# A change to a kernel

A Trainium2 kernel in Tile. Each change is traced through the code before it is run; then its result is given, and at the end why.

## The inputs

From the reference program:

~~~python
D_MODEL = 2048
BATCH = 1
SEQ = 512
DEPTH = 1
DEC_BATCH = 8
DEC_SEQ = 4
PAST_LEN = 2048
PAGE_SIZE = 128
HEAD_DIM = 128
MIX_WIDTH = D_MODEL
CONV_CH = D_MODEL // 4
ATTN_WIDTH = MIX_WIDTH - CONV_CH
N_ATTN_HEADS = ATTN_WIDTH // HEAD_DIM
DILATION_GROUPS = ((128, 1), (512, 4), (2048, 16))
HEADS_PER_GROUP = N_ATTN_HEADS // len(DILATION_GROUPS)
CONV_K = 31
FFN_HIDDEN = ((8 * D_MODEL + 2) // 3 + 255) // 256 * 256
ROPE_THETA = 10000.0
DEEPNORM_ALPHA = (2.0 * DEPTH) ** 0.25
DEEPNORM_BETA = (8.0 * DEPTH) ** -0.25
LN_EPS = 1e-5
Q_BLOCK = 128
ATTN_SCALE = HEAD_DIM ** -0.5
W_IN_COLS = 3 * ATTN_WIDTH + 2 * CONV_CH
SPLITS = (ATTN_WIDTH, 2 * ATTN_WIDTH, 3 * ATTN_WIDTH, 3 * ATTN_WIDTH + CONV_CH)
kernel_name = 'hymba_dilated_conformer_deepnorm_step'
_first_inputs = setup_inputs
_narrow_inputs = setup_inputs
~~~

The reference program's inputs, by name, type and shape:

~~~text
x_prompt: float32 [1, 512, 2048]
x_sample: float32 [8, 4, 2048]
cache_kv_w128: float32 [1, 8, 128, 2, 4, 128]
cache_kv_w512: float32 [1, 8, 512, 2, 4, 128]
cache_kv_w2048: float32 [1, 8, 2048, 2, 4, 128]
state_conv: float32 [1, 8, 30, 512]
w_in: float32 [1, 2048, 5632]
w_out: float32 [1, 2048, 2048]
conv_w: float32 [1, 31, 512]
conv_b: float32 [1, 512]
conv_ln_g: float32 [1, 512]
conv_ln_b: float32 [1, 512]
ln1_g: float32 [1, 2048]
ln1_b: float32 [1, 2048]
w_gate: float32 [1, 2048, 5632]
w_up: float32 [1, 2048, 5632]
w_down: float32 [1, 5632, 2048]
ln2_g: float32 [1, 2048]
ln2_b: float32 [1, 2048]
~~~

## The kernel

This version passes the check below. Parts that the changes do not touch are left out, as marked.

~~~python
from collections import deque
from contextlib import ExitStack
import concourse.bass as bass
import concourse.tile as tile
from concourse import mybir
from concourse._compat import with_exitstack
F32 = mybir.dt.float32
F32R = mybir.dt.float32r
ACTF = mybir.ActivationFunctionType
ALU = mybir.AluOpType
AXX = mybir.AxisListType.X
PSUM = bass.MemoryType.PSUM
DRAM = bass.MemoryType.DRAM
P = 128
NK = 16
NP = 512
NS = 32
T = NP + NS
H = T // 2
KS = 4
ALPHA = 2.0 ** 0.25
EPS = 1e-5
SCALE = 128.0 ** -0.5
TAPS = 31
CHUNKS = (4, 8, 8, 8, 8, 8)
HALVED = 4
NEG = -1e30
BUDGET = 2.1
FILL = (0.75, 0.45)
AHEAD = 3
class Job:
    def __init__(self, srcs, nk, rhs, start, cols, end, order=None, un=8, pre=None):
        self.srcs, self.nk, self.rhs, self.start, self.cols, self.end = srcs, nk, rhs, start, cols, end
        self.order = order or list(range(0, nk, KS))
        self.un, self.pre = un, pre or {}
FULL = (slice(0, H), slice(H, T))
@with_exitstack
def step_kernel(ctx: ExitStack, tc: tile.TileContext, I, O):
    nc = tc.nc
    pe, act, dve, pool, sp = nc.tensor, nc.scalar, nc.vector, nc.gpsimd, nc.sync
    cpool = ctx.enter_context(tc.tile_pool(name="cpool", bufs=1))
    main = ctx.enter_context(tc.tile_pool(name="main", bufs=1))
    wpool = ctx.enter_context(tc.tile_pool(name="wpool", bufs=1))
    dram = ctx.enter_context(tc.tile_pool(name="dram", bufs=1, space=DRAM))
    mm_ps = ctx.enter_context(tc.tile_pool(name="mm_ps", bufs=3, space=PSUM))
    sm_ps = ctx.enter_context(tc.tile_pool(name="sm_ps", bufs=2, space=PSUM))
    ctx.enter_context(tc.manual_schedule())
    xh = [main.tile([P, T], F32R, name=f"xh{k}") for k in range(NK)]
    xl = [main.tile([P, T], F32R, name=f"xl{k}") for k in range(NK)]
    mix = [main.tile([P, T], F32, name=f"mix{k}") for k in range(NK)]
    def mm_tile(name="mm"):
        return mm_ps.tile([P, 2, 512], F32, tag="mm", name=name)
    def sm_tile(name="sm"):
        return sm_ps.tile([P, 512], F32, tag="sm", name=name)
    def blocks4(ap):
        return ap.rearrange("p (a b) -> p a b", b=P)
    def halves(ap):
        return ap.rearrange("p (a b) -> p a b", a=2)
# ... lines 59 to 61 left out
    def advance(q):
        while q:
            try:
                return next(q[0]) or 0.0
            except StopIteration:
                q.popleft()
        return 0.0
    def wait(*flags):
        while not done.issuperset(flags):
            yield
    def later(n, f):
        timers.append([n, f])
# ... lines 74 to 95 left out
    def drain():
        while steps or chain or fill or aux or timers:
            tick()
    copies = []
    for g, (n, step) in enumerate(((128, 124), (512, 254), (2048, 292))):
        for b in range(8):
            for r in range(0, n - 4, step):
# ... lines 103 to 106 left out
    def copy_some(n):
        owed[0] += n
        while owed[0] >= owed[1] and copies:
            owed[0] -= owed[1]
            d, s = copies.pop()
            sp.dma_start(out=d, in_=s)
    jobs = []
    lo_engines = [pool]
    turn = [0]
    def split(raw, o):
        hi = wpool.tile([P, KS, P], F32R, tag="wh", name="wh", bufs=AHEAD + 3)
        lo = wpool.tile([P, KS, P], F32R, tag="wl", name="wl", bufs=AHEAD + 3)
        act.copy(out=hi, in_=raw[:, o:o + KS])
        def rest():
            e = lo_engines[turn[0] % len(lo_engines)]
            turn[0] += 1
            e.tensor_tensor(out=lo, in0=raw[:, o:o + KS], in1=hi.bitcast(F32), op=ALU.subtract)
        return hi, lo, rest
    def run():
        grans, units = [], []
        for job in jobs:
            seen = {}
            for i, k0 in enumerate(job.order):
                for n, src in enumerate(job.srcs):
                    u = k0 // job.un
                    if (n, u) not in seen:
                        lo = u * job.un
                        seen[n, u] = len(units)
                        units.append(src[:, lo:min(job.nk, lo + job.un)])
                    grans.append((job, i, n, k0, seen[n, u], k0 - u * job.un))
        raws, parts, rests = {}, {}, {}
        def load(u):
            if u < len(units) and u not in raws:
                raws[u] = wpool.tile([P, 8, P], F32, tag="raw", name="raw", bufs=4)
                sp.dma_start(out=raws[u][:, :units[u].shape[1]], in_=units[u])
        def ready(gi):
            if gi < len(grans) and gi not in parts:
                job, i, n, k0, u, o = grans[gi]
                load(u)
                *parts[gi], rests[gi] = split(raws[u], o)
                if gi + 1 == len(grans) or grans[gi + 1][4] != u:
                    for v in range(u + 1, u + 4):
                        load(v)
        width = 0
        out = None
        load(0)
        x_load(range(0, 4))
        load(1)
        x_load(range(4, 8))
        for gi, (job, i, n, k0, u, o) in enumerate(grans):
            if i == 0 and n == 0:
                out = job.start()
            here = i * len(job.srcs) + n
            for x in range(gi, gi + (AHEAD + 1 if gi >= 4 else 1)):
                ready(x)
                if x - 1 in rests:
                    rests.pop(x - 1)()
            if here in job.pre:
                job.pre[here]()
            if gi in rests:
                rests.pop(gi)()
            hi, lo = parts.pop(gi)
            ah, al = job.rhs
            for j in range(KS):
                for a, (w, x) in enumerate(((hi, ah), (hi, al), (lo, ah))):
                    for bank, cols in zip(out[n], job.cols):
                        pe.matmul(bank, lhsT=w[:, j, :], rhs=x[k0 + j][:, cols],
                                  start=(i == 0 and j == 0 and a == 0),
                                  stop=(i == len(job.order) - 1 and j == KS - 1 and a == 2))
            width += len(job.cols)
            if gi + 1 == len(grans) or grans[gi + 1][0] is not job:
                job.end(out)
            if width >= 2:
                width = 0
                tick()
            copy_some(len(job.cols))
    def full():
        t = mm_tile()
        return [[t[:, 0, :H], t[:, 1, :H]]]
    BLK = (0, 128, H - 128)
    class Norm:
        def __init__(self, pool_, tiles, half, size=4):
            self.tiles, self.o, self.ng, self.size = tiles, half * H, len(tiles) // size, size
            self.st = pool_.tile([P, 3, self.ng, 6], F32, tag="ln_st", name="ln_st", bufs=2)
            self.mv = pool_.tile([P, 3, 2], F32, tag="ln_mv", name="ln_mv", bufs=2)
            self.rs = pool_.tile([P, 3], F32, tag="ln_rs", name="ln_rs", bufs=2)
        def part(self, q):
            n = self.size
            if n == 1:
                ps = blocks4(sm_tile("ln_t"))
                for b, o in enumerate(BLK):
                    pe.transpose(ps[:, b], self.tiles[q][:, self.o + o:self.o + o + P], ident)
                for b in range(3):
                    dve.bn_stats(out=self.st[:, b, q, :], in_=ps[:, b])
                return
            for b, o in enumerate(BLK):
                ps = sm_tile("ln_t")
                for c in range(n):
                    pe.transpose(ps[:, c * P:(c + 1) * P], self.tiles[n * q + c][:, self.o + o:self.o + o + P], ident)
                dve.bn_stats(out=self.st[:, b, q, :], in_=ps)
                yield
        def finish(self):
            for b in range(3):
                dve.bn_aggr(out=self.mv[:, b, :], in_=self.st[:, b, :self.ng, :])
            act.activation(out=self.rs, in_=self.mv[:, :, 1], func=ACTF.Sqrt, bias=eps[:, 0:1], scale=1.0)
            dve.reciprocal(out=self.rs, in_=self.rs)
        def spread(self):
            bc = mm_tile("ln_bc")
            for b, o in enumerate(BLK):
                pe.matmul(bc[:, 0, o:o + P], lhsT=self.mv[:, b, 0:1].to_broadcast([P, P]), rhs=ident,
                          start=True, stop=True)
                pe.matmul(bc[:, 1, o:o + P], lhsT=self.rs[:, b:b + 1].to_broadcast([P, P]), rhs=ident,
                          start=True, stop=True)
            return bc[:, 0, :H], bc[:, 1, :H]
    pa = ExitStack()
    ap_ = pa.enter_context(tc.tile_pool(name="pa", bufs=1, reuse_waits="tile"))
    def hd(name):
        return ap_.tile([P, T], F32, tag="hd", name=name, bufs=4)
    def x_load(ks):
        for k in ks:
            sp.dma_start(out=mix[k], in_=I["xT"][k])
    def split_tiles(ks, cols, then=None):
        def f():
            if then:
                then()
            for k in ks:
                act.copy(out=xh[k][:, cols], in_=mix[k][:, cols])
                dve.tensor_tensor(out=xl[k][:, cols], in0=mix[k][:, cols], in1=xh[k][:, cols].bitcast(F32),
                                  op=ALU.subtract)
        return f
    ALL = slice(0, T)
    def ctile(name, shape, p=ap_):
        return p.tile(shape, F32, name="c_" + name)
    cname = {
# ... lines 241 to 244 left out
        "smask0": ctile("smask0", [P, 132]), "smask1": ctile("smask1", [P, 4]), "perm": ctile("perm", [P, P]),
        "ln1_g": ctile("ln1_g", [P, NK], cpool), "ln1_b": ctile("ln1_b", [P, NK], cpool),
        "ln2_g": ctile("ln2_g", [P, NK], cpool), "ln2_b": ctile("ln2_b", [P, NK], cpool),
    }
    def consts(names):
        for n in names:
            sp.dma_start(out=cname[n], in_=I[n])
    cw, cb, cg, cbb = (cname[n] for n in ("conv_w", "conv_b", "conv_ln_g", "conv_ln_b"))
    ident, cosT, sinT, perm = (cname[n] for n in ("ident", "cosT", "sinT", "perm"))
    m0, m2, sm0, sm1 = (cname[n] for n in ("mask0", "mask2", "smask0", "smask1"))
    l1g, l1b, l2g, l2b = (cname[n] for n in ("ln1_g", "ln1_b", "ln2_g", "ln2_b"))
    eps = cpool.tile([P, 1], F32, name="eps")
    ones = ap_.tile([P, 2], F32, name="ones")
    pool.memset(eps, EPS)
    pool.memset(ones, 1.0)
    act.copy(out=ones[:, 0:1], in_=eps)
    pool.memset(ones, 1.0)
    up, us = {}, {}
    def glu_start(c):
        u = ap_.tile([P, NP + 30 + 8 * 34], F32, tag="uh", name=f"uh{c}", bufs=2)
        up[c], us[c] = u[:, 0:NP + 30], u[:, NP + 30:].rearrange("p (b t) -> p b t", b=8)
        pool.memset(up[c][:, 0:30], 0.0)
        sp.dma_start(out=us[c][:, :, 0:30], in_=I["state_T"][:, c])
    def glu(c, ga, gg):
        sg = hd("sg")
        act.activation(out=sg[:, :H], in_=gg[0], func=ACTF.Sigmoid)
        act.activation(out=sg[:, H:], in_=gg[1], func=ACTF.Sigmoid)
        dve.tensor_tensor(out=up[c][:, 30:30 + H], in0=ga[0], in1=sg[:, :H], op=ALU.mult)
        dve.tensor_tensor(out=up[c][:, 30 + H:30 + NP], in0=ga[1][:, :NP - H], in1=sg[:, H:NP], op=ALU.mult)
        dve.tensor_tensor(out=us[c][:, :, 30:34],
                          in0=ga[1][:, NP - H:H].rearrange("p (b t) -> p b t", b=8),
                          in1=sg[:, NP:T].rearrange("p (b t) -> p b t", b=8), op=ALU.mult)
        def store():
            sp.dma_start(out=O["uT"][c][:, :NP], in_=up[c][:, 30:30 + NP])
            sp.dma_start(out=O["uT"][c][:, NP:].rearrange("p (b t) -> p b t", b=8), in_=us[c][:, :, 30:34])
        later(2, store)
        aux.append(conv(c))
        if c == 3:
            aux.append(conv_norm())
    def conv(c):
        z = mix[12 + c]
        zp, zs = z[:, :NP], z[:, NP:].rearrange("p (b t) -> p b t", b=8)
        for j in range(TAPS):
            w = cw[:, c, j:j + 1]
            ip, is_ = up[c][:, j:j + NP], us[c][:, :, j:j + 4]
            if j == 0:
                for o, i in ((zp, ip), (zs, is_)):
                    dve.tensor_scalar(out=o, in0=i, scalar1=w, scalar2=cb[:, c:c + 1], op0=ALU.mult, op1=ALU.add)
            else:
                for o, i in ((zp, ip), (zs, is_)):
                    dve.scalar_tensor_tensor(out=o, in0=i, scalar=w, in1=o, op0=ALU.mult, op1=ALU.add)
            yield 0.83
    def conv_norm():
        for half in range(2):
            n = Norm(ap_, mix[12:16], half)
            yield from n.part(0)
            n.finish()
            yield
            yield
            mu, rs = n.spread()
            yield
            for c in range(4):
                z = mix[12 + c][:, half * H:half * H + H]
                dve.tensor_tensor(out=z, in0=z, in1=mu, op=ALU.subtract)
                dve.tensor_tensor(out=z, in0=z, in1=rs, op=ALU.mult)
                act.activation(out=z, in_=z, func=ACTF.Silu, scale=cg[:, c:c + 1], bias=cbb[:, c:c + 1])
                yield 0.83
    WI = I["w_in"]
    X = (xh, xl)
    def two():
        return [full()[0], full()[0]]
    def first_consts():
        consts(["cosT", "sinT", "conv_w", "conv_b", "conv_ln_g", "conv_ln_b", "ident"])
        glu_start(0)
    pair = {}
    def gated(c):
        jobs.append(Job([WI[36 + c]], NK, X, full, FULL, lambda o: pair.update({c: o[0]})))
        jobs.append(Job([WI[40 + c]], NK, X, full, FULL, lambda o: glu(c, pair.pop(c), o[0]),
                        pre={0: lambda: glu_start(c)}))
    def per_group(tag, shape, bufs):
        made = {}
        def get(g):
            if g not in made:
                made[g] = ap_.tile(shape, F32, tag=tag, name=f"{tag}{g}", bufs=bufs)
            return made[g]
        return get
# ... lines 331 to 333 left out
    stp = [dram.tile([32, P], F32, name=f"stp{g}") for g in range(3)]
    sts = [dram.tile([2, P], F32, name=f"sts{g}") for g in range(3)]
    Qb = [dram.tile([P, P], F32, name=f"Qb{g}") for g in range(3)]
    Pb = [dram.tile([P, P], F32, name=f"Pb{g}") for g in range(3)]
    Pn = [dram.tile([P, 4], F32, name=f"Pn{g}") for g in range(3)]
    Ap = dram.tile([3, 16, P], F32, name="Ap")
    As = dram.tile([3, 16, 8], F32, name="As")
    def rope(t, out):
        sw = hd("sw")
        for i, c in enumerate(FULL):
            act.copy(out=sw[0:64, c], in_=t[i][64:128])
            act.copy(out=sw[64:128, c], in_=t[i][0:64])
            dve.tensor_tensor(out=out[:, c], in0=t[i], in1=cosT[:, c], op=ALU.mult)
        pool.tensor_tensor(out=sw, in0=sw, in1=sinT, op=ALU.mult)
        pool.tensor_tensor(out=out, in0=out, in1=sw, op=ALU.add)
    head = {}
    def q_end(g, h):
        def f(o):
            q = head["q", g, h] = mix[4 * g + h]
            rope(o[0], q)
            later(2, lambda: act.copy(out=qs(g)[:, h, :], in_=q[:, NP:]))
            if h == 3:
                chain.append(s_setup(g))
                fill.append(s_scores(g))
        return f
    def k_end(g, h):
        def f(o):
            k = head["k", g, h] = hd("k")
            rope(o[0], k)
            def rest():
                act.copy(out=ks(g)[:, h, :], in_=k[:, NP:])
                if h == 3:
                    done.add(("k", g))
                sp.dma_start(out=O["kT"][4 * g + h], in_=k)
            later(2, rest)
            steps.append(att_scores(g, h))
        return f
    def v_end(g, h):
        def f(o):
            v = head["v", g, h] = hd("v")
            for i, c in enumerate(FULL):
                act.copy(out=v[:, c], in_=o[0][i])
            def rest():
                act.copy(out=vs(g)[:, h, :], in_=v[:, NP:])
                sp.dma_start(out=O["vT"][4 * g + h], in_=v)
                if h == 3:
                    done.add(("v", g))
            later(1, rest)
            steps.append(att_values(g, h))
        return f
    def classes(ap, g):
        if g == 0:
            return ap[:, :NP].rearrange("p (n i) -> p n i", n=4)
        return ap[:, :NP].rearrange("p (i r) -> p r i", r=4)
    PT = {}
    def att_scores(g, h):
# ... lines 390 to 393 left out
        s = ap_.tile([P, 4, 2, P], F32, tag="S", name="S", bufs=1)
        st = stat(g)
        if g == 0:
            for n in range(4):
                lo = 1 if n == 0 else 0
                ps = blocks4(sm_tile("sc"))
                pe.matmul(ps[:, lo:2], lhsT=qc[:, n], rhs=kc[:, n - 1 + lo:n + 1], start=True, stop=True)
# ... lines 401 to 407 left out
            parts = [(n, a) for n in range(4) for a in range(2) if (n, a) != (0, 0)]
        else:
            ps = blocks4(sm_tile("sc"))
            for r in range(4):
                pe.matmul(ps[:, r], lhsT=qc[:, r], rhs=kc[:, r], start=True, stop=True)
            mask = m0[:, P:] if g == 1 else m2[:, :]
            sv = s.rearrange("p n a b -> p (n a) b")[:, 0:4]
            dve.tensor_tensor(out=sv, in0=ps, in1=mask.rearrange("p (a b) -> p a b", a=1).to_broadcast([P, 4, P]),
# ... lines 416 to 419 left out
        nb = ap_.tile([P, 4], F32, tag="nb", name="nb", bufs=2)
        dve.tensor_scalar(out=nb, in0=st[:, 0, h, :], scalar1=-SCALE, scalar2=None, op0=ALU.mult)
        yield
        for n in range(4):
            act.activation(out=rows[n], in_=rows[n], func=ACTF.Exp, bias=nb[:, n:n + 1], scale=SCALE,
                           accum_out=st[:, 1, h, n:n + 1])
        yield
        if g == 0:
            pt = ap_.tile([P, 8, P], F32, tag="PT", name="PT", bufs=1)
        else:
            pt = blocks4(mix[4 * g + h][:, :NP])
        for i0 in range(0, len(parts), 4):
            grp = parts[i0:i0 + 4]
            ps = blocks4(sm_tile("pt"))
            for i, (n, a) in enumerate(grp):
                pe.transpose(ps[:, i], s[:, n, a], ident)
            act.copy(out=pt[:, i0:i0 + len(grp)], in_=ps[:, :len(grp)])
        PT[g, h] = pt
        if h == 3:
            chain.appendleft(stat_out(g))
    def att_values(g, h):
        yield
        vc = classes(head.pop(("v", g, h)), g)
        ps = blocks4(sm_tile("vt"))
        for n in range(4):
            pe.transpose(ps[:, n], vc[:, n], ident)
        vn = ap_.tile([P, 4, P], F32, tag="vn", name="vn", bufs=1)
        act.copy(out=vn, in_=ps)
        yield
        pt = PT.pop((g, h))
        o = blocks4(sm_tile("pv"))
        for n in range(4):
            if g == 0 and n > 0:
                pe.matmul(o[:, n], lhsT=vn[:, n - 1], rhs=pt[:, 2 * n - 1], start=True, stop=False)
                pe.matmul(o[:, n], lhsT=vn[:, n], rhs=pt[:, 2 * n], start=False, stop=True)
            else:
                pe.matmul(o[:, n], lhsT=vn[:, n], rhs=pt[:, n], start=True, stop=True)
        act.copy(out=classes(mix[4 * g + h], g), in_=o)
        done.add(("pv", g, h))
    def stat_out(g):
        ps = sm_tile("st")
        pe.matmul(ps[:32, :P], lhsT=stat(g).rearrange("p s h n -> p (s h n)"), rhs=perm if g == 0 else ident,
                  start=True, stop=True)
        sb = ap_.tile([32, P], F32, tag="stsb", name="stsb", bufs=1)
        act.copy(out=sb, in_=ps[:32, :P])
        yield
        sp.dma_start(out=stp[g], in_=sb)
        done.add(("stat", g))
    def pair_rows(dr, b, tp):
        v = dr.rearrange("(h b t) e -> b h (t e)", h=4, b=8)[b][:, tp * 256:(tp + 1) * 256]
        return v.rearrange("(o h) x -> o h x", o=1).to_broadcast([P, 4, 256])
    def cached(g, i, load):
        b, tp = divmod(i, 2)
        if g == 0 and tp:
            return kept["c"]
        t = ap_.tile([P, 1024], F32, tag="sK", name="sK", bufs=3)
        load(t, b, tp)
        kept["c"] = t
        return t
    kept = {}
    def rows_of(dr, i):
        b, tp = divmod(i, 2)
        t = ap_.tile([P, 4, 2, P], F32, tag="sB", name="sB", bufs=3)
        sp.dma_start(out=t.rearrange("p h t e -> p h (t e)"), in_=pair_rows(dr, b, tp))
        return t
    def load_k(g):
        def f(t, b, tp):
            if g == 0:
                sp.dma_start(out=t[:, :512], in_=I["c0"][b][:, :512])
            else:
                src = I[f"c{g}"][b].rearrange("(i r) c -> i r c", r=4 ** g)
                sp.dma_start(out=halves(t), in_=src[:, 2 * tp:2 * tp + 2, :512])
        return f
    def load_v(g):
        def f(t, b, tp):
            if g == 0:
                sp.dma_start(out=t[:, :512], in_=I["v0t"][b].rearrange("e h i -> e (h i)"))
            else:
                sp.dma_start(out=halves(t), in_=I[f"v{g}t"][b][:, 2 * tp:2 * tp + 2].rearrange("e t h i -> e t (h i)"))
        return f
    S_T = {}
    def over_caches(g, dr, load, target):
        got = {}
        def fetch(i):
            if i < 16:
                got[i] = cached(g, i, load), rows_of(dr, i)
# ... lines 506 to 520 left out
    def s_setup(g):
        yield
        yield
        ps = sm_tile("qt")
        pe.transpose(ps[:, :P], qs(g).rearrange("p h c -> p (h c)"), ident)
        qT = ap_.tile([P, P], F32, tag="qT", name="qT", bufs=1)
        act.copy(out=qT, in_=ps[:, :P])
        yield
        sp.dma_start(out=Qb[g], in_=qT)
        done.add(("q", g))
        yield
    def s_scores(g):
        yield from wait(("q", g))
        st = S_T[g] = ap_.tile([P, P], F32, tag="Sc", name="Sc", bufs=2)
        yield from over_caches(g, Qb[g], load_k(g), lambda h, c: st[:, h * 32 + c:h * 32 + c + 1])
        done.add(("scores", g))
    def s_softmax(g):
        yield from wait(("scores", g), ("k", g))
        pr = ap_.tile([P, 4, P], F32, tag="sB", name="pr", bufs=3)
# ... lines 540 to 545 left out
        ps = sm_tile("ss")
# ... lines 547 to 556 left out
        ms = ap_.tile([P, 2], F32, tag="ms", name="ms", bufs=2)
        nb = ap_.tile([P, 1], F32, tag="nbs", name="nbs", bufs=2)
# ... lines 559 to 564 left out
        sp.dma_start(out=Pb[g], in_=sx[:, :P])
        sp.dma_start(out=Pn[g], in_=sx[:, P:])
        done.add(("soft", g))
        yield
    def s_values(g):
        yield from wait(("soft", g))
        yield from over_caches(g, Pb[g], load_v(g), lambda h, c: mix[4 * g + h][:, NP + c:NP + c + 1])
    def s_new(g):
        yield from wait(("v", g))
        pn = ap_.tile([P, P, 4], F32, tag="sB", name="pn", bufs=3)
        sp.dma_start(out=pn.rearrange("p x t -> p (x t)"),
                     in_=Pn[g].rearrange("(o x) t -> o (x t)", o=1).to_broadcast([P, 512]))
# ... lines 577 to 581 left out
        rn = ap_.tile([P, 4, NS], F32, tag="qT", name="rn", bufs=1)
# ... lines 583 to 587 left out
    def combine():
        yield from wait(*[(n, g) for n in ("stat", "soft") for g in range(3)])
        yield
        n = ap_.tile([16, 3, 2, 136], F32, tag="PT", name="nat", bufs=1)
        for g in range(3):
            d = n[:, g]
            if g == 0:
                sv = stp[g].rearrange("(s h n) (r j) -> h r s n j", s=2, h=4, r=4)
                for h in range(4):
                    for s in range(2):
                        sp.dma_start(out=d[4 * h:4 * h + 4, s, :P].rearrange("r (n j) -> r n j", n=4), in_=sv[h][:, s])
            else:
                sp.dma_start(out=d[:, :, :P], in_=stp[g].rearrange("(s r) p -> r s p", s=2))
            sp.dma_start(out=d[:, :, P:], in_=sts[g].rearrange("s (r x) -> r s x", x=8))
        yield
        yield
        w = hd("comb")[:16].rearrange("r (a x) -> r a x", a=4)
        M, E, D = w[:, 0], w[:, 1:4], n[:, :, 1]
# ... lines 606 to 609 left out
        yield
        act.activation(out=E, in_=E, func=ACTF.Exp, scale=SCALE)
        yield
        dve.tensor_tensor(out=D, in0=D, in1=E, op=ALU.mult)
        dve.tensor_tensor(out=M, in0=D[:, 0], in1=D[:, 1], op=ALU.add)
        dve.tensor_tensor(out=M, in0=M, in1=D[:, 2], op=ALU.add)
        dve.reciprocal(out=M, in_=M)
        dve.tensor_tensor(out=E, in0=E, in1=Mb, op=ALU.mult)
        yield
        sp.dma_start(out=Ap.rearrange("g r x -> r g x"), in_=E[:, :, :P])
        sp.dma_start(out=As.rearrange("g r x -> r g x"), in_=E[:, :, P:])
        yield
        asb["t"] = ap_.tile([P, 3, 4, NS], F32, tag="S", name="asb", bufs=1)
        sp.dma_start(out=asb["t"].rearrange("p g h x -> p (g h x)"),
                     in_=As.rearrange("(o g) r x -> o (g r x)", o=1).to_broadcast([P, 384]))
        done.add("weights")
        yield
    asb = {}
    def scale_prompt():
        yield from wait("weights")
        got = {}
        def fetch(i):
            if i < 12:
                got[i] = a = hd("abc")
                sp.dma_start(out=a[:, :NP], in_=Ap[i // 4][4 * (i % 4):4 * (i % 4) + 4].rearrange(
                    "(o r) x -> o (r x)", o=1).to_broadcast([P, NP]))
        fetch(0)
        yield
        for i in range(12):
            fetch(i + 1)
            yield
            yield from wait(("pv", i // 4, i % 4))
            o = mix[i][:, :NP].rearrange("p (i r) -> p r i", r=4)
            dve.tensor_tensor(out=o, in0=o, in1=got.pop(i)[:, :NP].rearrange("p (r i) -> p r i", r=4), op=ALU.mult)
            if i % 4 == 3:
                done.add(("scaled", i // 4))
    def scale_sample(g):
        yield from wait("weights")
        for h in range(4):
            o = mix[4 * g + h][:, NP:]
            dve.tensor_tensor(out=o, in0=o, in1=asb["t"][:, g, h], op=ALU.mult)
        done.add(("sample", g))
        yield
    def after(e, f):
        def g(o):
            e(o)
            f()
        return g
    def add(m, e):
        jobs.append(Job([WI[m]], NK, X, full, FULL, e))
    def queries(g, hs=range(4)):
        for h in hs:
            add(4 * g + h, q_end(g, h))
    def keys_known(g):
        chain.append(s_softmax(g))
        fill.append(s_values(g))
        if g == 0:
            fill.append(s_new(0))
        if g == 2:
            chain.append(combine())
            fill.append(scale_sample(0))
            aux.append(scale_prompt())
    def key(g, h):
        e = k_end(g, h)
        if h == 3:
            e = after(e, lambda: keys_known(g))
        add(12 + 4 * g + h, e)
    def value(g, h):
        e = v_end(g, h)
        if h == 3 and g:
            e = after(e, lambda: fill.extend([s_new(g), scale_sample(g)]))
        add(24 + 4 * g + h, e)
    jobs.append(Job([WI[36], WI[40]], NK, X, two, FULL, lambda o: glu(0, o[0], o[1]), un=KS,
                    pre={0: split_tiles(range(0, 4), ALL),
                         1: split_tiles(range(4, 8), ALL, lambda: x_load(range(8, 16))),
                         2: split_tiles(range(8, 12), ALL), 3: split_tiles(range(12, 16), ALL), 7: first_consts}))
    queries(0, (0, 1))
    jobs[-1].pre[0] = lambda: consts(["mask0", "mask2", "smask0", "smask1", "perm",
                                      "ln1_g", "ln1_b", "ln2_g", "ln2_b"])
    gated(1)
# ... lines 690 to 703 left out
    KORD = (12, 0, 4, 8)
    pc = {}
    def until(*flags):
        while not done.issuperset(flags):
            tick()
    def start_b():
        lo_engines[:] = [pool, dve]
        credit["rate"] = FILL[1]
        aux.append(second_half())
    def second_half():
        for g in (3, 0, 1, 2):
# ... lines 715 to 717 left out
            for k in ks_:
                act.copy(out=xh[k][:, FULL[1]], in_=mix[k][:, FULL[1]])
            yield
            for k in ks_:
                dve.tensor_tensor(out=xl[k][:, FULL[1]], in0=mix[k][:, FULL[1]], in1=xh[k][:, FULL[1]].bitcast(F32),
                                  op=ALU.subtract)
                yield 0.4
        done.add("second half")
    def open_pc():
        until("spread")
        assert not fill and not aux
        pa.close()
        p = pc["p"] = ctx.enter_context(tc.tile_pool(name="pc", bufs=1, reuse_waits="tile"))
        pc["fh"] = [p.tile([P, T], F32R, name=f"fh{j}") for j in range(8)]
        pc["fl"] = [p.tile([P, T], F32R, name=f"fl{j}") for j in range(8)]
        FX[0][:], FX[1][:] = pc["fh"], pc["fl"]
    FX = ([], [])
    def tmp(name):
        if not pc:
            return hd(name)
        return pc["p"].tile([P, T], F32, tag="tmp", name=name, bufs=4)
    def half_cols(half):
        return slice(half * H, half * H + H)
    def y_tile(m, half):
        xr = tmp("xres")
        sp.dma_start(out=xr[:, :H], in_=I["xT"][m][:, half_cols(half)])
        return xr
    def y_evac(m, half, ps, xr):
        cols = half_cols(half)
        dve.scalar_tensor_tensor(out=mix[m][:, cols], in0=xr[:, :H], scalar=ALPHA, in1=ps, op0=ALU.mult, op1=ALU.add)
    def skewed(n, per, *stages):
        for i in range(n + len(stages) - 1):
            for d, f in enumerate(stages):
                if 0 <= i - d < n:
                    f(i - d)
            if i % per == per - 1:
                yield
    def x1_apply(half, n, per):
        cols = half_cols(half)
        n.finish()
        yield
        yield
        mu, rs = n.spread()
        done.add("spread")
        yield
        def norm(m):
            y = mix[m][:, cols]
            dve.tensor_tensor(out=y, in0=y, in1=mu, op=ALU.subtract)
            dve.tensor_tensor(out=y, in0=y, in1=rs, op=ALU.mult)
        def affine(m):
            y = mix[m][:, cols]
            act.activation(out=y, in_=y, func=ACTF.Identity, scale=l1g[:, m:m + 1], bias=l1b[:, m:m + 1])
            act.copy(out=xh[m][:, cols], in_=y)
        def low(m):
            pool.tensor_tensor(out=xl[m][:, cols], in0=mix[m][:, cols], in1=xh[m][:, cols].bitcast(F32), op=ALU.subtract)
        yield from skewed(NK, per, norm, affine, low)
        done.add(("x1", half))
    norms = {}
    def part_of(n, q):
        yield
        yield from n.part(q)
    def y_done(m, half):
        if m == 3:
            norms[half] = Norm(pc.get("p", ap_), mix, half)
        if m % 4 == 3:
            steps.append(part_of(norms[half], m // 4))
        if m == NK - 1:
            steps.append(move(chain, x1_apply(half, norms[half], 1 + half)))
    def move(q, g):
        q.append(g)
        return
        yield
    def quad():
        a, b = full()[0], full()[0]
        return [[a[0]], [a[1]], [b[0]], [b[1]]]
    def quad_end(o):
        for i in range(4):
            y_evac(i, 0, o[i][0], y_tile(i, 0))
        y_done(3, 0)
    pend = {}
    def one_half(m):
        def f():
            if m % 2 == 0:
                pend["t"] = full()[0]
            return [[pend["t"][m % 2]]]
        return f
    WO = I["w_out"]
    jobs.append(Job([WO[i] for i in range(4)], NK, X, quad, FULL[:1], quad_end, order=KORD, un=KS,
                    pre={0: split_tiles(range(12, 16), FULL[0], start_b),
                         2: split_tiles(range(0, 4), FULL[0], lambda: until(("scaled", 0))),
                         6: split_tiles(range(4, 8), FULL[0], lambda: until(("scaled", 1))),
                         11: split_tiles(range(8, 12), FULL[0], lambda: until(("scaled", 2)))}))
    for half in range(2):
        for m in range(0 if half else 4, NK):
            def end(o, m=m, half=half):
                y_evac(m, half, o[0][0], norms.pop("x"))
                if half and m == 3:
                    open_pc()
                y_done(m, half)
            pre = {1: lambda m=m, half=half: norms.update(x=y_tile(m, half))}
            if half and m == 0:
                pre[0] = lambda: until("second half")
            jobs.append(Job([WO[m]], NK, X, one_half(m), FULL[half:half + 1], end, pre=pre))
    def swiglu(j, pg_, pu_, cols):
        s, f = tmp("sil"), tmp("f")
        o = 0
        for a, b, c in zip(pg_, pu_, cols):
            act.activation(out=s[:, c], in_=a, func=ACTF.Silu)
            dve.tensor_tensor(out=f[:, c], in0=b, in1=s[:, c], op=ALU.mult)
        c = slice(cols[0].start, cols[-1].stop)
        act.copy(out=FX[0][j][:, c], in_=f[:, c])
        dve.tensor_tensor(out=FX[1][j][:, c], in0=f[:, c], in1=FX[0][j][:, c].bitcast(F32), op=ALU.subtract)
    def x1_there(half):
        while ("x1", half) not in done:
            tick()
        if half:
            return
        owed[:] = [0, (2 * (3 * 44 * 4 - 16 * 2) - 8) // len(copies)]
    held = {}
    def down_add(m, c, cols, o):
        for bank, s in zip(o, cols):
            if c == 0:
                dve.scalar_tensor_tensor(out=mix[m][:, s], in0=mix[m][:, s], scalar=ALPHA, in1=bank,
                                         op0=ALU.mult, op1=ALU.add)
            else:
                dve.tensor_tensor(out=mix[m][:, s], in0=mix[m][:, s], in1=bank, op=ALU.add)
    def x2_apply(half, n, tail):
        cols = half_cols(half)
        n.finish()
        if not tail:
            yield
            yield
        mu, rs = n.spread()
        rsb = tmp("rsb")
        if tail:
            act.copy(out=rsb[:, :H], in_=rs)
        yield
        def centre(m):
            dve.tensor_tensor(out=mix[m][:, cols], in0=mix[m][:, cols], in1=mu, op=ALU.subtract)
        def norm(m):
            y = mix[m][:, cols]
            if tail and m % 3 == 0:
                pool.tensor_tensor(out=y, in0=y, in1=rsb[:, :H], op=ALU.mult)
            else:
                dve.tensor_tensor(out=y, in0=y, in1=rs, op=ALU.mult)
        def affine(m):
            y = mix[m][:, cols]
            act.activation(out=y, in_=y, func=ACTF.Identity, scale=l2g[:, m:m + 1], bias=l2b[:, m:m + 1])
        def store(m):
            sp.dma_start(out=O["yT"][m][:, cols], in_=mix[m][:, cols])
        yield from skewed(NK, 2, centre, norm, affine, store)
    def z_done(m, half):
        size = 1 if half else 4
        if m == size - 1:
            norms[half] = Norm(pc["p"], mix, half, size)
        if m % size == size - 1:
            steps.append(part_of(norms[half], m // size))
        if m == NK - 1:
            if half:
                drain()
            steps.append(move(chain, x2_apply(half, norms[half], half == 1)))
    WG, WU, WD = I["w_gate"], I["w_up"], I["w_down"]
    ff = 0
    for c, nf in enumerate(CHUNKS):
        last = c == len(CHUNKS) - 1
        todo = [(j, half) for half in range(2) for j in range(HALVED)] if c == 0 else []
        todo += [(j, None) for j in range(HALVED if c == 0 else 0, nf)]
        for i, (j, half) in enumerate(todo):
            if half is None:
                cols = FULL
                starts = (full, full)
            else:
                cols = FULL[half:half + 1]
                starts = (one_half(0), one_half(1))
            pre = {0: lambda h=half: x1_there(h)} if c == 0 and j == 0 else None
            jobs.append(Job([WG[ff + j]], NK, X, starts[0], cols, lambda o: held.update(g=o[0]), pre=pre))
            jobs.append(Job([WU[ff + j]], NK, X, starts[1], cols,
                            lambda o, j=j, cols=cols: swiglu(j, held.pop("g"), o[0], cols)))
        for half in range(2) if last else (None,):
            for m in range(NK):
                cols = FULL if half is None else FULL[half:half + 1]
                def end(o, m=m, c=c, cols=cols, half=half):
                    down_add(m, c, cols, o[0])
                    if half is not None:
                        z_done(m, half)
                jobs.append(Job([WD[m][:, ff:ff + nf]], nf, FX, full if half is None else one_half(m), cols, end))
        ff += nf
    run()
    drain()
    assert not copies
def _constants(np):
    inv = (10000.0 ** (-np.arange(64, dtype=np.float64) / 64)).astype(np.float32)
    pos = np.concatenate([np.arange(NP), 2048 + np.tile(np.arange(4), 8)]).astype(np.float32)
    ang = (inv[:, None] * pos[None, :]).astype(np.float64)
    cos, sin = np.cos(ang).astype(np.float32), np.sin(ang).astype(np.float32)
    i = np.arange(P)
    q, k = i[:, None], i[None, :]
    no = np.float32(NEG)
    t = (i % 4)[:, None]
    n = np.arange(4)[None, :]
    perm = np.zeros((P, P), np.float32)
    perm[i, (i % 4) * 32 + i // 4] = 1.0
# ... lines 920 to 930 left out
_OUTS = {
    "yT": (NK, P, T), "kT": (12, P, T), "vT": (12, P, T), "uT": (4, P, T),
    "nsc": (8, 26 * 512), "n0": (8, 124, 1024), "n1": (8, 508, 1024), "n2": (8, 2044, 1024),
}
def kernel(x_prompt, x_sample, cache_kv_w128, cache_kv_w512, cache_kv_w2048, state_conv, w_in, w_out, conv_w, conv_b,
# ... lines 936 to 941 left out
    def cols(w, n):
        return ca(np.asarray(w)[0].reshape(NK, P, n, P).transpose(2, 1, 0, 3))
    def vec(v):
        v = np.asarray(v)[0]
        return ca(v.reshape(-1, P).T)
# ... lines 947 to 949 left out
    arrays = {
        "xT": ca(x.T).reshape(NK, P, T),
        "w_in": cols(w_in, 44), "w_out": cols(w_out, 16), "w_gate": cols(w_gate, 44), "w_up": cols(w_up, 44),
        "w_down": ca(np.asarray(w_down)[0].reshape(44, P, NK, P).transpose(2, 1, 0, 3)),
        "c0": cs[0].reshape(8, 128, 1024), "c1": cs[1].reshape(8, 512, 1024), "c2": cs[2].reshape(8, 2048, 1024),
        "v0t": ca(cs[0][:, :, 1].transpose(0, 3, 2, 1)),
# ... lines 956 to 965 left out
    I = {k: nc.dram_tensor("in_" + k, v.shape, mybir.dt.from_np(v.dtype), kind="ExternalInput").ap() for k, v in arrays.items()}
    O = {k: nc.dram_tensor("out_" + k, s, F32, kind="ExternalOutput").ap() for k, s in _OUTS.items()}
# ... lines 968 to 974 left out
    u = ca(o["uT"].reshape(512, T).T)
    outs = [y[:NP].reshape(1, NP, 2048), y[NP:].reshape(8, 4, 2048)]
    for g, n in enumerate((128, 512, 512)):
        outs.append(ca(kv[NP - n:NP, :, 4 * g:4 * g + 4]).reshape(1, 1, n, 2, 4, P))
    outs.append(ca(u[NP - 30:NP]).reshape(1, 1, 30, 512))
    for g, n in enumerate((128, 512, 2048)):
        new = kv[NP:, :, 4 * g:4 * g + 4].reshape(8, 4, 2, 4, P)
        outs.append(np.concatenate([o[f"n{g}"].reshape(8, n - 4, 2, 4, P), new], axis=1)[None])
    outs.append(np.concatenate([o["nsc"].reshape(8, 26, 512), u[NP:].reshape(8, 4, 512)], axis=1)[None])
    return tuple(outs)
~~~

## The check

Each version is built for the chip and then run in the instruction-level simulator with its race detector on. The run must end, and the outputs must be finite and agree with the reference within bounds. A version can fail by a data race, a semaphore race, a deadlock, NaN or inf, wrong values, a read of memory that it has not written, or a refusal by the build. The simulator fills memory that was never written with NaN and refuses most reads of bytes that still belong to an earlier tile. Tile gives a tile its slot at its first write; tiles of one tag take their slots in the order in which the code first writes them, while other ready work may be reordered; a deadlock over slots is found when the kernel is built. The race detector takes semaphore waits and drains, with what follows from them, as order. Queue order serves between TensorE's matmuls and transposes, except in the row-tile case below; on another engine it does not order a compute instruction's write after an earlier compute instruction's read, whatever the distance. It also counts as data races, when nothing orders them, two engines on one PSUM bank and 32-partition quadrant, reads included; two matmuls from different row tiles of one tiling mode into one bank and quadrant; and two Pool instructions in which different Q7 cores both read or both write the same 16 partitions, the cores being counted from each operand's start partition. A wait on an engine's compute instruction covers its earlier compute instructions. Most reads of SBUF or PSUM bytes last written under another tensor's name are refused, padding included.

## Change 1, to the kernel above

~~~diff
--- before.py
+++ after.py
@@ -16,7 +16,7 @@
 NP = 512
 NS = 32
 T = NP + NS
-H = T // 2
+H = 288
 KS = 4
 ALPHA = 2.0 ** 0.25
 EPS = 1e-5
@@ -34,6 +34,7 @@
         self.order = order or list(range(0, nk, KS))
         self.un, self.pre = un, pre or {}
 FULL = (slice(0, H), slice(H, T))
+BLK = ((0, 128, H - 128), (0, 128))
 @with_exitstack
 def step_kernel(ctx: ExitStack, tc: tile.TileContext, I, O):
     nc = tc.nc
@@ -182,11 +183,10 @@
             copy_some(len(job.cols))
     def full():
         t = mm_tile()
-        return [[t[:, 0, :H], t[:, 1, :H]]]
-    BLK = (0, 128, H - 128)
+        return [[t[:, 0, :H], t[:, 1, :T - H]]]
     class Norm:
         def __init__(self, pool_, tiles, half, size=4):
-            self.tiles, self.o, self.ng, self.size = tiles, half * H, len(tiles) // size, size
+            self.tiles, self.o, self.blk, self.ng, self.size = tiles, half * H, BLK[half], len(tiles) // size, size
             self.st = pool_.tile([P, 3, self.ng, 6], F32, tag="ln_st", name="ln_st", bufs=2)
             self.mv = pool_.tile([P, 3, 2], F32, tag="ln_mv", name="ln_mv", bufs=2)
             self.rs = pool_.tile([P, 3], F32, tag="ln_rs", name="ln_rs", bufs=2)
@@ -194,30 +194,32 @@
             n = self.size
             if n == 1:
                 ps = blocks4(sm_tile("ln_t"))
-                for b, o in enumerate(BLK):
+                for b, o in enumerate(self.blk):
                     pe.transpose(ps[:, b], self.tiles[q][:, self.o + o:self.o + o + P], ident)
-                for b in range(3):
+                for b in range(len(self.blk)):
                     dve.bn_stats(out=self.st[:, b, q, :], in_=ps[:, b])
                 return
-            for b, o in enumerate(BLK):
+            for b, o in enumerate(self.blk):
                 ps = sm_tile("ln_t")
                 for c in range(n):
                     pe.transpose(ps[:, c * P:(c + 1) * P], self.tiles[n * q + c][:, self.o + o:self.o + o + P], ident)
                 dve.bn_stats(out=self.st[:, b, q, :], in_=ps)
                 yield
         def finish(self):
-            for b in range(3):
+            n = len(self.blk)
+            for b in range(n):
                 dve.bn_aggr(out=self.mv[:, b, :], in_=self.st[:, b, :self.ng, :])
-            act.activation(out=self.rs, in_=self.mv[:, :, 1], func=ACTF.Sqrt, bias=eps[:, 0:1], scale=1.0)
-            dve.reciprocal(out=self.rs, in_=self.rs)
+            act.activation(out=self.rs[:, :n], in_=self.mv[:, :n, 1], func=ACTF.Sqrt, bias=eps[:, 0:1], scale=1.0)
+            dve.reciprocal(out=self.rs[:, :n], in_=self.rs[:, :n])
         def spread(self):
             bc = mm_tile("ln_bc")
-            for b, o in enumerate(BLK):
+            for b, o in enumerate(self.blk):
                 pe.matmul(bc[:, 0, o:o + P], lhsT=self.mv[:, b, 0:1].to_broadcast([P, P]), rhs=ident,
                           start=True, stop=True)
                 pe.matmul(bc[:, 1, o:o + P], lhsT=self.rs[:, b:b + 1].to_broadcast([P, P]), rhs=ident,
                           start=True, stop=True)
-            return bc[:, 0, :H], bc[:, 1, :H]
+            n = self.blk[-1] + P
+            return bc[:, 0, :n], bc[:, 1, :n]
     pa = ExitStack()
     ap_ = pa.enter_context(tc.tile_pool(name="pa", bufs=1, reuse_waits="tile"))
     def hd(name):
@@ -272,7 +274,7 @@
         dve.tensor_tensor(out=up[c][:, 30:30 + H], in0=ga[0], in1=sg[:, :H], op=ALU.mult)
         dve.tensor_tensor(out=up[c][:, 30 + H:30 + NP], in0=ga[1][:, :NP - H], in1=sg[:, H:NP], op=ALU.mult)
         dve.tensor_tensor(out=us[c][:, :, 30:34],
-                          in0=ga[1][:, NP - H:H].rearrange("p (b t) -> p b t", b=8),
+                          in0=ga[1][:, NP - H:T - H].rearrange("p (b t) -> p b t", b=8),
                           in1=sg[:, NP:T].rearrange("p (b t) -> p b t", b=8), op=ALU.mult)
         def store():
             sp.dma_start(out=O["uT"][c][:, :NP], in_=up[c][:, 30:30 + NP])
@@ -304,7 +306,7 @@
             mu, rs = n.spread()
             yield
             for c in range(4):
-                z = mix[12 + c][:, half * H:half * H + H]
+                z = mix[12 + c][:, FULL[half]]
                 dve.tensor_tensor(out=z, in0=z, in1=mu, op=ALU.subtract)
                 dve.tensor_tensor(out=z, in0=z, in1=rs, op=ALU.mult)
                 act.activation(out=z, in_=z, func=ACTF.Silu, scale=cg[:, c:c + 1], bias=cbb[:, c:c + 1])
@@ -736,15 +738,14 @@
         if not pc:
             return hd(name)
         return pc["p"].tile([P, T], F32, tag="tmp", name=name, bufs=4)
-    def half_cols(half):
-        return slice(half * H, half * H + H)
     def y_tile(m, half):
         xr = tmp("xres")
-        sp.dma_start(out=xr[:, :H], in_=I["xT"][m][:, half_cols(half)])
+        xr = xr[:, FULL[half]]
+        sp.dma_start(out=xr, in_=I["xT"][m][:, FULL[half]])
         return xr
     def y_evac(m, half, ps, xr):
-        cols = half_cols(half)
-        dve.scalar_tensor_tensor(out=mix[m][:, cols], in0=xr[:, :H], scalar=ALPHA, in1=ps, op0=ALU.mult, op1=ALU.add)
+        cols = FULL[half]
+        dve.scalar_tensor_tensor(out=mix[m][:, cols], in0=xr, scalar=ALPHA, in1=ps, op0=ALU.mult, op1=ALU.add)
     def skewed(n, per, *stages):
         for i in range(n + len(stages) - 1):
             for d, f in enumerate(stages):
@@ -753,7 +754,7 @@
             if i % per == per - 1:
                 yield
     def x1_apply(half, n, per):
-        cols = half_cols(half)
+        cols = FULL[half]
         n.finish()
         yield
         yield
@@ -842,22 +843,22 @@
             else:
                 dve.tensor_tensor(out=mix[m][:, s], in0=mix[m][:, s], in1=bank, op=ALU.add)
     def x2_apply(half, n, tail):
-        cols = half_cols(half)
+        cols = FULL[half]
         n.finish()
         if not tail:
             yield
             yield
         mu, rs = n.spread()
-        rsb = tmp("rsb")
+        rsb = tmp("rsb")[:, cols]
         if tail:
-            act.copy(out=rsb[:, :H], in_=rs)
+            act.copy(out=rsb, in_=rs)
         yield
         def centre(m):
             dve.tensor_tensor(out=mix[m][:, cols], in0=mix[m][:, cols], in1=mu, op=ALU.subtract)
         def norm(m):
             y = mix[m][:, cols]
             if tail and m % 3 == 0:
-                pool.tensor_tensor(out=y, in0=y, in1=rsb[:, :H], op=ALU.mult)
+                pool.tensor_tensor(out=y, in0=y, in1=rsb, op=ALU.mult)
             else:
                 dve.tensor_tensor(out=y, in0=y, in1=rs, op=ALU.mult)
         def affine(m):
~~~

### Trace

1. The diff, hunk by hunk.
 - `H = 288`: `FULL` becomes (0:288, 288:544), widths 288 and 256. Everything reading `H` or `FULL` shifts.
 - Module-level `BLK = ((0, 128, H - 128), (0, 128))`: block starts per half, (0, 128, 160) and (0, 128).
 - `full()`: bank 0 view is `t[:, 0, :288]`, bank 1 view is `t[:, 1, :256]`. The old inner `BLK` goes.
 - `Norm`: `self.blk` per half. `part`, `finish` and `spread` loop over it. `ln_st`, `ln_mv` and `ln_rs` keep their shapes.
 - `glu`: the sample slice of `ga[1]` ends at `T - H`.
 - `conv_norm`: `z` is taken by `FULL[half]`.
 - `half_cols` is removed. `y_tile`, `y_evac` and `x1_apply` use `FULL[half]`, and `xr` is sliced before its load.
 - `x2_apply`: `rsb` is sliced by `cols`, and its copy and its reader use that slice.
 No semaphore, tag or buffer count changes.

2. Projection jobs with `full` or `two` and `FULL`. `zip(out[n], job.cols)` pairs bank 0 (288 columns) with `x[..][:, 0:288]` and bank 1 (256 columns) with `x[..][:, 288:544]`. Both views start at their bank and fit in 512 fp32, and output and moving widths agree: 288/288 and 256/256. Nothing is wrong here.

3. `glu`. Does every piece have equal widths? `ga[0]` is 288 against `sg[:, :288]` and `up[c][:, 30:318]`. The second piece has `ga[1][:, :224]`, `sg[:, 288:512]` (224) and `up[c][:, 318:542]` (224). The third has `ga[1][:, 224:256]`, 32 columns as 8 by 4, `sg[:, 512:544]` (32), and `us[c][:, :, 30:34]`, 8 by 4. `act.activation(out=sg[:, H:], in_=gg[1])` is 256 to 256. All match.

4. `rope`, `v_end` and `swiglu` with full columns iterate over `FULL` together with the views `t[i]`: 288 and 256 on both sides. In `rope`, `sw[0:64, c]` from `t[i][64:128]` has the same widths again. Closed by `for i, c in enumerate(FULL)`.

5. `Norm` half 0. `self.o = 0`, with blocks 0:128, 128:256 and 160:288. Their union is 0:288, and the overlap 160:256 gets the same statistics twice. `spread` covers `bc[:, 0, 0:288]`, returned as `:n` with n = 160 + 128 = 288. Every returned column is written.

6. `Norm` half 1. `self.o = 288`, with blocks 288:416 and 416:544, ending exactly at T. In `finish`, `n = 2`: `bn_aggr` writes `mv[:, 0:2]`, and the Sqrt reads `self.mv[:, :2, 1]` and writes `rs[:, :2]`, so the unwritten third column is never read. `spread` returns 256 columns, all written. With `size == 1`, `ps[:, b]` is written for b = 0, 1 and `bn_stats` reads those two only. This holds.

7. `conv_norm` consumers: `z` has 288 or 256 columns against `mu` and `rs` of 288 or 256. `x1_apply` and `x2_apply` use `cols = FULL[half]` against the same widths. `rsb` is `tmp("rsb")[:, 288:544]` in the tail. `act.copy(out=rsb, in_=rs)` writes the 256 columns that pool later reads. No unwritten byte is read.

8. Jobs that use only one half. `quad` was not touched by the diff:
 `a, b = full()[0], full()[0]`, `return [[a[0]], [a[1]], [b[0]], [b[1]]]`.
 The job is `Job([WO[i] for i in range(4)], NK, X, quad, FULL[:1], quad_end, ...)`. Its `cols` is `[slice(0, 288)]` for all four sources. Do all four output views have 288 columns?
 - n = 0: `out[0] = [a[0]]` = `t[:, 0, :288]`, rhs `xh[k][:, 0:288]`: 288 against 288.
 - n = 1: `out[1] = [a[1]]` = `t[:, 1, :256]`, rhs `xh[k][:, 0:288]`: the output has 256 columns and the moving operand 288.
 - n = 2: 288/288. n = 3: 256/288 again.
 The matmul is `pe.matmul(bank, lhsT=w[:, j, :], rhs=x[k0 + j][:, cols], ...)`, with nothing that trims either side. `order=KORD` starts at k0 = 12, so the first bad instruction is the first matmul of source 1 there. In the old code both views were 272 wide, like both halves, so the bank index could stand free of the half.

9. Does the mismatch also reach the vector engine? `quad_end` calls `y_evac(i, 0, o[i][0], y_tile(i, 0))`. For i = 1, `in0=xr` has 288 columns, `in1=ps` 256, and `out=mix[1][:, 0:288]` 288. That is a three-operand instruction with unequal element counts.

10. `one_half` is also unchanged: `return [[pend["t"][m % 2]]]`.
 - w_out half 0, m = 4: bank 0, 288/288. m = 5: bank 1, 256 against 288. m = 15: 256 against 288.
 - w_out half 1, m = 0: bank 0 view 288, rhs 256 wide. m = 1: 256/256.
 - Chunk 0 gates for half 0 use `one_half(0)` (288, fine), but the up job uses `one_half(1)`, 256 against 288.
 - Last chunk w_down: odd m in half 0 and even m in half 1 mismatch.
 So the fault recurs at every one-half job whose bank parity differs from the half.

11. Could the mismatch be legal? A matmul computes `lhsT.T @ rhs`, and the Trainium skill (TensorE: Matmul & The Clock Gate) describes streaming N moving columns in and writing N output columns. A [128, 256] output for a [128, 288] product is not a valid pairing. The exact wording of the builder's message is not shown, but this is an operand shape error visible when the instruction is made, and the `scalar_tensor_tensor` of step 9 is a second one.

12. Could something fail earlier? The w_out job follows all w_in jobs in `run()`. In their printed lines, steps 2 to 7 found matched widths. `att_scores`, `combine`, `second_half` and `_constants` are partly left out; no shown line of theirs indexes by `H` apart from `FULL[1]` in `second_half`, which reads and writes the same columns. SBUF and PSUM allocations do not grow: `[P, 2, 512]` and `[P, T]` tiles keep their shapes. Races or slot deadlocks would be found only after all instructions exist, and the malformed matmul is made while they are being traced.

13. Weighing. The uneven split was carried through `Norm`, `glu`, the residual load and both apply steps, but `quad` and `one_half` still hand out bank views sized by bank index rather than by half. The first bad instruction is the `quad` job's source 1, a 256-column output for a 288-column moving operand, and it is met on every schedule. Were the builder to let it pass, wrong values or unwritten columns in `mix` rows would be the next result, but that is less likely than a refusal. The forecast is that the build refuses the kernel on mismatched operand shapes.

Verdict before the run: the build refuses it (chance of passing: 2 in 100).

### Result

The version was refused by the build.

~~~text
AssertionError: matmul output free dimension mismatch: expected 288 (rhs free dimension), but got 256
  line 970, in kernel: step_kernel(tc, I, O)
  line 906, in step_kernel: run()
  line 174, in run: pe.matmul(bank, lhsT=w[:, j, :], rhs=x[k0 + j][:, cols],
~~~

## Trying a fix

Step 8 found it: in `quad`'s source 1, `a[1]` is bank 1's view, `T - H` = 256 columns (got), against rhs `FULL[0]`, 288 (expected). Views need their half's width, whichever bank; `one_half`, which step 10 lists, needs the same at its three calls.

~~~diff
--- before.py
+++ after.py
@@ -790,6 +790,6 @@
         yield
     def quad():
-        a, b = full()[0], full()[0]
-        return [[a[0]], [a[1]], [b[0]], [b[1]]]
+        a, b = mm_tile(), mm_tile()
+        return [[t[:, i, :H]] for t in (a, b) for i in range(2)]
     def quad_end(o):
         for i in range(4):
@@ -797,9 +797,10 @@
         y_done(3, 0)
     pend = {}
-    def one_half(m):
+    def one_half(m, half):
+        n = FULL[half].stop - FULL[half].start
         def f():
             if m % 2 == 0:
-                pend["t"] = full()[0]
-            return [[pend["t"][m % 2]]]
+                pend["t"] = mm_tile()
+            return [[pend["t"][:, m % 2, :n]]]
         return f
     WO = I["w_out"]
@@ -819,5 +820,5 @@
             if half and m == 0:
                 pre[0] = lambda: until("second half")
-            jobs.append(Job([WO[m]], NK, X, one_half(m), FULL[half:half + 1], end, pre=pre))
+            jobs.append(Job([WO[m]], NK, X, one_half(m, half), FULL[half:half + 1], end, pre=pre))
     def swiglu(j, pg_, pu_, cols):
         s, f = tmp("sil"), tmp("f")
@@ -890,5 +891,5 @@
             else:
                 cols = FULL[half:half + 1]
-                starts = (one_half(0), one_half(1))
+                starts = (one_half(0, half), one_half(1, half))
             pre = {0: lambda h=half: x1_there(h)} if c == 0 and j == 0 else None
             jobs.append(Job([WG[ff + j]], NK, X, starts[0], cols, lambda o: held.update(g=o[0]), pre=pre))
@@ -902,5 +903,5 @@
                     if half is not None:
                         z_done(m, half)
-                jobs.append(Job([WD[m][:, ff:ff + nf]], nf, FX, full if half is None else one_half(m), cols, end))
+                jobs.append(Job([WD[m][:, ff:ff + nf]], nf, FX, full if half is None else one_half(m, half), cols, end))
         ff += nf
     run()
~~~

Every one-half job now writes a view of 288 or 256 columns that equals its moving slice, and `y_evac`, `swiglu` and `down_add` read the same width. Tile shapes, banks and the three `mm` slots stay as they were. The remaining risk is that `Norm.part` yields twice instead of three times in half 1, which shifts queued work, or that a left-out line assumes equal halves. Both seem small, so a pass is likely. Chance of passing: 86 in 100.

The patched version passed the check.

The pass confirms that the views sized by half cure the fault, without added order; the patched version was not run on a chip. Nothing of the uneven split is given up. The `quad` and `one_half` hunks ran only together, so the run proves neither alone. "at its three calls" is a miscount: `one_half` has four calls on three lines, since `starts = (one_half(0), one_half(1))` holds two, and all four are patched.

## Why change 1 failed

Outside FP8 DoubleRow, a matmul's output view and its rhs must have equal free sizes. The rule comes from the builder's message; N columns streamed in and N written out, in the Trainium skill (TensorE: Matmul & The Clock Gate), fit it. Before the change `H = T // 2` protected these lines: both banks' views and both halves were 272 wide, so a bank's view fitted either half.

On a chip. The build refuses this version, so no program exists and nothing reaches a chip.

The trace in hindsight. The forecast of a refusal was right, and step 8 decided it. The result settles the doubt of step 11, whether the builder refuses such a pair. The further mismatches of step 9, in `y_evac`, and of step 10, in the `one_half` jobs, were not reached by the failing run; in the patched version both are gone, since the same views now carry the half's width. Step 10's rule also covers the chunk 0 gate for half 1 (288 against 256), which it does not list. Step 12 rested partly on left-out lines of `att_scores`, `combine`, `second_half` and `_constants`; the traceback shows no earlier refusal, and the patched version's pass bears the step out.

To carry over. When a change makes two equal halves unequal, check every helper that hands out a view by bank index or parity, and compare its width with the half its caller computes, including helpers that the diff leaves untouched.
